# A change to a kernel

A Trainium2 kernel in Tile for eight cores. Each change is traced through the code before it is run; then its result is given, and at the end why.

## The inputs

From the reference program:

~~~python
D_MODEL = 1024
BATCH = 1
SEQ = 1024
DEPTH = 1
CONV_DIM = D_MODEL
CONV_KERNEL = 31
POOL_DIM = D_MODEL
POOL_WINDOWS = (2, 4, 8, 16)
N_POOL_GROUPS = len(POOL_WINDOWS)
POOL_GROUP_DIM = POOL_DIM // N_POOL_GROUPS
POOL_OUT_GROUP_DIM = D_MODEL // N_POOL_GROUPS
D_FF = 2816
FFN_KERNEL = 3
IN_COLS = 2 * CONV_DIM + POOL_DIM + 2 * D_MODEL
EPS = 1e-6
kernel_name = "hybrid_gated_conformer_pool_block"
_drawn_inputs = setup_float32
def setup_float32(seed: int = 0) -> dict:
    key = jax.random.key(0)
    ks = jax.random.split(key, 20)
    f32 = jnp.float32
    nrm = lambda k, shape: jax.random.normal(k, shape, f32)
    L, D = DEPTH, D_MODEL
    return {
        "x": nrm(ks[0], (BATCH, SEQ, D)),
        "w_in": nrm(ks[1], (L, D, IN_COLS)) * D ** -0.5,
        "b_in": nrm(ks[2], (L, IN_COLS)) * 0.02,
        "conv_dw_w": nrm(ks[3], (L, CONV_KERNEL, CONV_DIM)) * CONV_KERNEL ** -0.5,
        "conv_dw_b": nrm(ks[4], (L, CONV_DIM)) * 0.02,
        "conv_ln_g": 1.0 + 0.05 * nrm(ks[5], (L, CONV_DIM)),
        "conv_ln_b": 0.02 * nrm(ks[6], (L, CONV_DIM)),
        "conv_w_out": nrm(ks[7], (L, CONV_DIM, D)) * CONV_DIM ** -0.5,
        "pool_w": nrm(ks[8], (L, N_POOL_GROUPS, POOL_GROUP_DIM, POOL_OUT_GROUP_DIM)) * POOL_GROUP_DIM ** -0.5,
        "pool_scale": 1.0 + 0.05 * nrm(ks[9], (L, D)),
        "mix_w_out": nrm(ks[10], (L, D, D)) * D ** -0.5,
        "norm_mix": 1.0 + 0.05 * nrm(ks[11], (L, D)),
        "ffn_w_up": nrm(ks[12], (L, D, 2 * D_FF)) * D ** -0.5,
        "ffn_dw_w": nrm(ks[13], (L, FFN_KERNEL, 2 * D_FF)) * FFN_KERNEL ** -0.5,
        "ffn_dw_b": nrm(ks[14], (L, 2 * D_FF)) * 0.02,
        "ffn_w_down": nrm(ks[15], (L, D_FF, D)) * D_FF ** -0.5,
        "norm_ffn": 1.0 + 0.05 * nrm(ks[16], (L, D)),
        "norm_final": 1.0 + 0.05 * nrm(ks[17], (D,)),
    }
def setup_float32(seed=0):
    import zlib
    import numpy as np
    out = dict(_drawn_inputs(seed))
    spreads = {}
    factors = {'b_in': 6.445,
     'conv_dw_b': 4.413,
     'conv_ln_g': 2.858,
     'conv_ln_b': 8.0,
     'ffn_dw_b': 4.066,
     'pool_scale': 3.492,
     'norm_ffn': 2.711}
    for name, (base, spread) in spreads.items():
        noise = np.random.default_rng([zlib.crc32(name.encode()), seed]).standard_normal(out[name].shape)
        drawn = base * np.exp(spread * noise) if base else spread * noise
        out[name] = __import__('jax').numpy.asarray(drawn.astype(out[name].dtype))
    for name, factor in factors.items():
        out[name] = (out[name] * factor).astype(out[name].dtype)
    return out
def setup_inputs():
    return {k: jnp.asarray(v).astype(jnp.bfloat16) for k, v in setup_float32(0).items()}
~~~

## The kernel

This version passes the check below.

~~~python
import concourse.bass as bass
from concourse import mybir
from concourse.libnrt import CoreAddress, get_dma_mask_from_physical, logical_to_physical_core_id
BF = mybir.dt.bfloat16
F32 = mybir.dt.float32
ACT = mybir.ActivationFunctionType
ALU = mybir.AluOpType
ENG = mybir.EngineType
GROUPS = [list(range(8))]
EPS = 1e-6
T = 1024
D = 1024
KW = 31
NS = 34
FM = 256
FX = 384
F0X = 2048
XA = 212
XB = 924
F = 2816
KG = [(0,), (1,), (2,), (3,), (4, 5), (6, 7)]
XG = [[(0, 4), (1, 5), (2, 6, 3, 7)], [(0, 4, 1, 5), (2, 6, 3, 7)]]
XI = [{k: (g, ks.index(k)) for g, ks in enumerate(gs) for k in ks} for gs in XG]
XK = [0, 4, 1, 5, 2, 6, 3, 7]
KI = {k: (g, ks.index(k)) for g, ks in enumerate(KG) for k in ks}
MESH = ("core_a", "core_b", "hbm")
def input_shard_spec():
    return {
        "conv_dw_w": (None, None, MESH),
        "conv_dw_b": (None, MESH),
    }
def kernel(tc, ins, outs):
    with (
        tc.sbuf_pool(name="sb", bufs=1) as sb,
        tc.sbuf_pool(name="wk", bufs=2) as wk,
        tc.manual_schedule(),
    ):
        with tc.psum_pool(name="pacc", bufs=1) as pacc, tc.psum_pool(name="ps", bufs=5) as psp:
            _body(tc, tc.nc, ins, outs[0], sb, wk, psp, pacc)
def _body(tc, nc, ins, out, sb, wk, psp, pacc):
    def bank(shape, name, dt=F32):
        return psp.tile(shape, dt, tag="ps", name=name)
    epsx = sb.tile([128, 2], F32, name="epsx")
    nc.vector.memset(epsx[:, 0:1], D * EPS)
    nc.vector.memset(epsx[:, 1:2], EPS)
    dum = sb.tile([128, 8], F32, name="dum")
    def preload(func, col, src=None):
        src = epsx[:, 0:1] if src is None else src
        p = src.shape[0]
        nc.scalar.activation(dum[0:p, col:col + 1], src, func, scale=0.0, bias=epsx[0:p, 0:1])
    xo = sb.tile([128, D], BF, name="xo")
    w_in = ins["w_in"][0].rearrange("(k p) n -> p k n", p=128)
    w_own = [sb.tile([128, 8, 128], BF, name=f"wown{j}") for j in range(3)]
    va0 = sb.tile([8, 128], BF, name="va0")
    va1 = sb.tile([6, 128], BF, name="va1")
    cw = sb.tile([KW, 128], BF, name="cw")
    b3 = ins["b_in"][0, 0:3072].rearrange("(j r p) -> j r p", r=8, p=128)
    b2 = ins["b_in"][0, 3072:5120].rearrange("(r j p) -> r j p", r=8, p=128)
    for arm in tc.SwitchCoreId([ENG.SP], n=128):
        rank = arm.logical % 8
        for c in (0, 512):
            nc.sync.dma_start(out=xo[:, c:c + 512], in_=ins["x"][0, 128 * rank:128 * rank + 128, c:c + 512])
        nc.sync.dma_start(out=va0[:], in_=ins["norm_mix"][0].rearrange("(k p) -> k p", p=128))
        for j in (1, 0):
            c = 128 * rank + 1024 * j
            for k in (0, 4):
                nc.sync.dma_start(out=w_own[j][:, k:k + 4, :], in_=w_in[:, k:k + 4, c:c + 128])
        nc.sync.dma_start(out=va1[0:3, :], in_=b3[:, rank, :])
        nc.sync.dma_start(out=va1[3:5, :], in_=b2[rank, :, :])
        nc.sync.dma_start(out=va1[5:6, :], in_=ins["conv_dw_b"][:])
        nc.sync.dma_start(out=cw[:], in_=ins["conv_dw_w"][0])
    preload(ACT.Sqrt, 0)
    wz = sb.tile([128, 512], BF, name="wz")
    nc.vector.memset(wz[:], 0.0)
    def keep_warm(n, name):
        pw = bank([128, 512], name)
        for _ in range(n):
            nc.tensor.matmul(pw[:], lhsT=wz[:, 0:128], rhs=wz[:], start=True, stop=True)
    keep_warm(7, "ps_k0")
    pid_s = nc.sync.partition_id()
    par_s = pid_s % 2
    def load_w(j):
        nc.sync.dma_start(out=w_own[j][:], in_=w_in[:, :, bass.ds(pid_s * 128 + j * 1024, 128)])
    ident = sb.tile([128, 128], BF, name="ident")
    nc.gpsimd.memset(ident[:], 0.0)
    nc.gpsimd.affine_select(
        out=ident[:], in_=ident[:], compare_op=ALU.not_equal, fill=1.0, base=0,
        pattern=[[-1, 128]], channel_multiplier=1,
    )
    ident32 = sb.tile([128, 128], BF, name="ident32")
    nc.vector.tensor_scalar_mul(ident32[:], ident[:], 32.0)
    identp = sb.tile([128, 128], BF, name="identp")
    nc.vector.tensor_scalar_mul(
        identp[:].rearrange("p (s q m) -> p s q m", s=2, q=4),
        ident[:].rearrange("p (s m q) -> p s q m", s=2, q=4), 32.0,
    )
    hT = [sb.tile([128, 8, len(ks), 128], BF, name=f"hT{g}", tag=f"hT{g}") for g, ks in enumerate(KG)]
    u4 = sb.tile([128, 4, 264], BF, name="u4")
    nc.gpsimd.memset(u4[:, :, 0:8], 0.0)
    snd_p = sb.tile([128, 8, 2, 80], BF, name="snd_p")
    snd_u = sb.tile([128, 8, 128], BF, name="snd_u")
    snd_g = sb.tile([128, 8, 2, 128], BF, name="snd_g", tag="go1")
    rcv_p = sb.tile([128, 8, 2, 80], BF, name="rcv_p")
    rcv_u = sb.tile([128, 8, 128], BF, name="rcv_u")
    rcv_g = sb.tile([128, 8, 2, 128], BF, name="rcv_g", tag="pa1")
    nc.gpsimd.memset(snd_p[:, 0, 0, 0:16], 0.0)
    et = sb.tile([128, 4, NS, 32], BF, name="et", tag="et")
    va_t = sb.tile([128, 8], F32, name="va_t")
    va_b = sb.tile([128, 6], F32, name="va_b")
    va_q = sb.tile([128, 4, 2], F32, name="va_q")
    va_r = sb.tile([6, 4, 4, 32], BF, name="va_r")
    def to_columns(dst, src, n):
        pt = bank([128, 64], "ps_t", BF)
        nc.tensor.transpose(pt[:, 0:n], src[0:n, :], ident[0:n, 0:n])
        nc.vector.tensor_copy(dst[:, 0:n], pt[:, 0:n])
    def norm_send(cc, src, ssum, rest, gcol, hs, dst, sems, nm, after=lambda: None):
        sr = sb.tile([128, 2], F32, name=f"sr{nm}")
        nc.scalar.activation(sr[:, 0:1], ssum, ACT.Sqrt, bias=rest)
        nc.vector.reciprocal(sr[:, 1:2], sr[:, 0:1])
        dt = sb.tile([128, 128], BF, name=f"diag{nm}")
        nc.vector.tensor_scalar_mul(dt[:], identp[:], sr[:, 1:2])
        after()
        pss = []
        for ks in KG:
            ps = pss[-1][:, 1:2, :] if ks == (3,) else bank([128, 2, 128], "ps_x")[:]
            for i, k in enumerate(ks):
                nc.tensor.matmul(
                    ps[:, i, :], lhsT=src[:, 128 * k:128 * k + 128], rhs=dt[:], start=True, stop=True
                )
            pss.append(ps)
        for g, ks in enumerate(KG):
            for i, k in enumerate(ks):
                if g % 2 == 0:
                    nc.vector.tensor_scalar_mul(hs[g][:, i, :], pss[g][:, i, :], gcol(k))
                else:
                    nc.scalar.activation(hs[g][:, i, :], pss[g][:, i, :], ACT.Copy, scale=gcol(k))
            cc.remote_dma_broadcast_einops(
                dst[g][:], hs[g][:], remote_sem=sems[g], repeat="R p k t -> S p R k t"
            )
        for g in range(len(KG)):
            cc.wait_inc(sems[g], 16, acquire=[dst[g][:]])
    def rhs_h(k, h):
        return hT[KI[k][0]][:, 4 * h:4 * h + 4, KI[k][1], :]
    def proj(lhs, h, name, mid=None, at=0):
        ps = bank([128, 512], name)
        for k in range(8):
            if k == at and mid:
                mid()
            nc.tensor.matmul(ps[:], lhsT=lhs(k), rhs=rhs_h(k, h), start=(k == 0), stop=(k == 7))
        return ps
    def rhs_q(k, q):
        t = hT[KI[k][0]][:, :, KI[k][1], :]
        return t.rearrange("p r (s q m) -> p r s q m", s=2, q=4)[:, :, :, q, :]
    def by_phase(ps):
        return ps[:].rearrange("p (s q m) -> p s q m", s=8, q=4)
    def in_order(dst):
        return dst.rearrange("p s (m q) -> p s q m", q=4)
    def uout(g, pg, pv):
        sg = wk.tile([128, 256], BF, name="sg", tag="sg")
        nc.scalar.activation(sg[:], pg, ACT.Sigmoid, bias=va_q[:, g, 1:2])
        nc.vector.scalar_tensor_tensor(
            out=u4[:, g, 8:264], in0=pv, scalar=va_q[:, g, 0:1], in1=sg[:], op0=ALU.add, op1=ALU.mult,
        )
    cwr = sb.tile([KW, 4, 4, 32], BF, name="cwr")
    rev = sb.tile([KW, 39], BF, name="rev")
    nc.gpsimd.memset(rev[:], 0.0)
    nc.gpsimd.affine_select(
        out=rev[:], in_=rev[:], compare_op=ALU.not_equal, fill=1.0, base=-33,
        pattern=[[1, 39]], channel_multiplier=1,
    )
    mk = sb.tile([128, 32], BF, name="mk")
    nc.gpsimd.tensor_tensor(mk[:], ident[:, 0:32], ident[:, 32:64], ALU.add)
    nc.gpsimd.tensor_tensor(mk[:], mk[:], ident[:, 64:96], ALU.add)
    nc.gpsimd.tensor_tensor(mk[:], mk[:], ident[:, 96:128], ALU.add)
    def build_taps():
        ps = bank([128, 5, 41], "ps_w")
        nc.tensor.matmul(ps[:, 4, 0:6], lhsT=va1[:], rhs=ident[0:6, 0:6], start=True, stop=True)
        for g in range(4):
            nc.tensor.matmul(
                ps[:, g, 0:39], lhsT=cwr[:, g, :, :].rearrange("k q c -> k (q c)"), rhs=rev[:],
                start=True, stop=True,
            )
            nc.tensor.matmul(
                ps[:, g, 39:41], lhsT=va_r[:, g, :, :].rearrange("k q c -> k (q c)"), rhs=ident[0:6, 0:2],
                start=True, stop=True,
            )
        wt = sb.tile([128, 4, NS], F32, name="wt")
        for q in range(4):
            sl = slice(32 * q, 32 * q + 32)
            nc.vector.tensor_copy(wt[sl, :, :], ps[sl, 0:4, 3 - q:3 - q + NS])
        nc.vector.tensor_copy(va_q[:], ps[:, 0:4, 39:41])
        nc.vector.tensor_copy(va_b[:], ps[:, 4, 0:6])
        for g in range(4):
            (nc.gpsimd if g < 2 else nc.vector).tensor_tensor(
                et[:, g, :, :], mk[:].unsqueeze(1).to_broadcast([128, NS, 32]),
                wt[:, g, :].unsqueeze(2).to_broadcast([128, NS, 32]), ALU.mult,
            )
    def conv(p0, p1):
        ps = bank([128, p1 - p0, 256], "ps_c")
        for p in range(p0, p1):
            n = 9 - p // 2
            for j in range(n):
                for g in range(4):
                    nc.tensor.matmul(
                        ps[32 * g:32 * g + 32, p - p0, :], lhsT=et[:, g, 4 * j + p, :],
                        rhs=u4[:, g, 8 - j:264 - j], start=(j == 0 and p == p0), stop=(j == n - 1),
                        skip_group_check=True,
                    )
        for p in range(p0, p1):
            dst = snd_u[:].rearrange("c s (x m p) -> c p x s m", x=2, p=4)[:, p]
            src = ps[:, p - p0, :].rearrange("c (x s m) -> c x s m", x=2, s=8)
            if p % 2:
                nc.vector.tensor_scalar_add(dst, src, va_b[:, 5:6])
            else:
                nc.scalar.activation(dst, src, ACT.Identity, bias=va_b[:, 5:6])
    sums = []
    sumt = sb.tile([128, 3200], F32, name="sumt", tag="sumt")
    rcv_pf = rcv_p[:].rearrange("p r x t -> p (r x) t")
    def pool_sum(g):
        prev = sums[g - 1] if g else rcv_pf
        sh = 1 << g
        n = 16 - 4 * g
        lo = 2 * sh - 1
        o = (0, 1280, 2240, 2880)[g]
        cur = sumt[:, o:o + n * 80].rearrange("p (n t) -> p n t", n=n)
        off = 0 if g == 0 else 4
        for eng, a, b in ((nc.vector, 0, 8), (nc.gpsimd, 8, 16)) if g == 0 else ((nc.gpsimd, 0, n),):
            eng.tensor_tensor(
                cur[:, a:b, lo:80], prev[:, off + a:off + b, lo:80], prev[:, off + a:off + b, lo - sh:80 - sh], ALU.add
            )
        sums.append(cur)
    def pool_fix():
        for g in range(4):
            nc.gpsimd.tensor_tensor(
                sums[g][:, 0:3:2, 16:32], sums[g][:, 0:3:2, 16:32],
                cor[:, g, :].unsqueeze(1).to_broadcast([128, 2, 16]), ALU.mult
            )
    def pool_out(g):
        nc.vector.scalar_tensor_tensor(
            out=pooled[:, 2 * g:2 * g + 2, :].rearrange("p r (x t) -> p (r x) t", x=2),
            in0=sums[g][:, 0:4, 16:80], scalar=1.0 / (2 << g),
            in1=rcv_pf[:, 4 * g:4 * g + 4, 16:80], op0=ALU.mult, op1=ALU.subtract,
        )
    with tc.collective(
        replica_groups=GROUPS, shared_outs=[t[:] for t in hT] + [rcv_p[:], rcv_u[:], rcv_g[:]], sems=9
    ) as cc:
        ss = sb.tile([128, 6], F32, name="ss")
        nc.vector.memset(ss[:, 4:5], D * EPS)
        junk = wk.tile([128, D], BF, name="junk", tag="junk")
        for i, (a, m, b) in enumerate(((0, XA, 512), (512, XB, D))):
            nc.scalar.activation(junk[:, a:m], xo[:, a:m], ACT.Square, accum_out=ss[:, 1 - i:2 - i])
            nc.vector.scalar_tensor_tensor(
                out=junk[:, m:b], in0=xo[:, m:b], scalar=1.0, in1=xo[:, m:b], op0=ALU.mult, op1=ALU.mult,
                accum_out=ss[:, 2 + i:3 + i],
            )
        nc.vector.tensor_reduce(out=ss[:, 5:6], in_=ss[:, 1:5], op=ALU.add, axis=mybir.AxisListType.X)
        hs0 = [sb.tile([128, len(ks), 128], BF, name=f"hsa{g}", tag=f"hs{g}") for g, ks in enumerate(KG)]
        norm_send(cc, xo, ss[:, 0:1], ss[:, 5:6], lambda k: va_t[:, k:k + 1], hs0, hT, cc.sems[0:6], "a",
                  after=lambda: to_columns(va_t, va0, 8))
        preload(ACT.Sigmoid, 1, hs0[5][:, 1, 0:1])
        nc.vector.tensor_copy(
            cwr[:], cw[:].rearrange("k (g c) -> k g c", g=4).unsqueeze(2).to_broadcast([KW, 4, 4, 32])
        )
        nc.vector.tensor_copy(
            va_r[:], va1[:].rearrange("k (g c) -> k g c", g=4).unsqueeze(2).to_broadcast([6, 4, 4, 32])
        )
        identf = sb.tile([128, 128], F32, name="identf")
        nc.vector.tensor_copy(identf[:], ident[:])
        pairf = sb.tile([128, 128], F32, name="pairf")
        for i in range(2):
            nc.vector.tensor_tensor(pairf[:, 64 * i:64 * i + 64], identf[:, 0:64], identf[:, 64:128], ALU.add)
        quadf = sb.tile([128, 4, 32], F32, name="quadf")
        nc.vector.tensor_copy(quadf[:], mk[:].unsqueeze(1).to_broadcast([128, 4, 32]))
        onesm = sb.tile([128, 128], BF, name="onesm")
        nc.vector.memset(onesm[:], 1.0 / 1024.0)
        onesf = sb.tile([128, 128], F32, name="onesf")
        nc.vector.memset(onesf[:], 1.0)
        nhalf = sb.tile([128, 2], F32, name="nhalf")
        nc.vector.memset(nhalf[:], -0.5)
        corr = sb.tile([128, 8, 4, 16], F32, name="corr")
        io = sb.tile([128, 16], F32, name="io")
        nc.gpsimd.iota(io[:], pattern=[[1, 16]], base=1, channel_multiplier=0, allow_small_or_imprecise_dtypes=True)
        nc.vector.memset(corr[:], 1.0)
        for g in range(4):
            w = float(2 << g)
            nc.vector.tensor_scalar(corr[:, 0, g, :], io[:], w, 1.0 / w, op0=ALU.min, op1=ALU.mult)
        nc.vector.reciprocal(corr[:, 0, :, :], corr[:, 0, :, :])
        pid_v = nc.vector.partition_id()
        cor = sb.tile([128, 4, 16], F32, name="cor")
        nc.vector.tensor_copy(cor[:], corr[:, bass.ds(pid_v, 1), :, :].rearrange("p o g t -> p (o g) t"))
        hm4 = sb.tile([128, 4], F32, name="hm4")
        nc.vector.memset(hm4[:], 1.0)
        nc.vector.memset(hm4[:, 0:1], 0.0)
        hm = sb.tile([128, 2], F32, name="hm")
        nc.vector.tensor_copy(hm[:, 0:1], hm4[:, bass.ds(pid_v // 2, 1)])
        nc.vector.tensor_scalar(hm[:, 1:2], hm[:, 0:1], -1.0, 1.0, op0=ALU.mult, op1=ALU.add)
        keep_warm(3, "ps_k1")
        vb = sb.tile([24, 128], BF, name="vb")
        w_gab = sb.tile([128, 8, 256], BF, name="w_gab", tag="go0")
        w_p = sb.tile([128, 4, 2, 256], BF, name="w_p", tag="pa0")
        ps_b = sb.tile([128, D], BF, name="ps_b")
        w_u = sb.tile([128, 8, 2, FM], BF, name="w_u")
        vf = sb.tile([4, 2, FM + FX], BF, name="vf")
        gfr = sb.tile([128, 512], BF, name="gfr")
        xe = sb.tile([128, 512], BF, name="xe")
        xq = sb.tile([128, 2, 256], BF, name="xq")
        nc.gpsimd.tensor_copy(w_own[2][0:1, 0, 0:1], hT[1][0:1, 7, 0, 0:1])
        load_w(2)
        nc.sync.dma_start(out=w_gab[:], in_=w_in[:, :, bass.ds(pid_s * 256 + 3072, 256)])
        for i, n in enumerate(("conv_ln_g", "conv_ln_b", "norm_ffn")):
            nc.sync.dma_start(out=vb[8 * i:8 * i + 8, :], in_=ins[n][0].rearrange("(k p) -> k p", p=128))
        def load_full(t, name, parts, which):
            v = ins[name][0].rearrange("(k p) n -> p k n", p=128)
            n = 8 // parts
            for h in which:
                nc.sync.dma_start(out=t[:, n * h:n * h + n, :], in_=v[:, n * h:n * h + n, :])
        nc.sync.dma_start(out=w_p[:], in_=ins["pool_w"][0].rearrange("g (k p) n -> p g k n", p=128))
        nc.sync.dma_start(out=ps_b[:], in_=ins["pool_scale"][0:1, :].to_broadcast([128, D]))
        def load_gain():
            for e in range(2):
                nc.sync.dma_start(
                    out=gfr[64 * e:64 * e + 64, :],
                    in_=ins["norm_final"][512 * e:512 * e + 512].unsqueeze(0).to_broadcast([64, 512]),
                )
        def load_rows():
            for e in range(2):
                nc.sync.dma_start(
                    out=xe[64 * e:64 * e + 64, :],
                    in_=ins["x"][0, bass.ds(pid_s * 64, 64), 512 * e:512 * e + 512],
                )
            for c in range(4):
                nc.sync.dma_start(
                    out=xq[32 * c:32 * c + 32, :, :],
                    in_=ins["x"][0, bass.ds(pid_s * 64 + 512, 64), 256 * c:256 * c + 256].rearrange(
                        "(t b) n -> t b n", b=2
                    ),
                )
        w_o = sb.tile([128, 8, D], BF, name="w_o", tag="w_o")
        load_full(w_o, "conv_w_out", 4, range(4))
        w_m = sb.tile([128, 8, D], BF, name="w_m", tag="w_m")
        up_v = ins["ffn_w_up"][0].rearrange("(k p) n -> p k n", p=128)
        def load_up(part):
            k, j = 4 * (part // 2), part % 2
            nc.sync.dma_start(out=w_u[:, k:k + 4, j, :], in_=up_v[:, k:k + 4, bass.ds(pid_s * FM + F * j, FM)])
        def load_taps():
            for j in range(2):
                for c0, cols in ((0, bass.ds(pid_s * FM + F * j, FM)), (FM, bass.ds(par_s * FX + F0X + F * j, FX))):
                    n = FX if c0 else FM
                    nc.sync.dma_start(out=vf[0:3, j, c0:c0 + n], in_=ins["ffn_dw_w"][0, :, cols])
                    nc.sync.dma_start(out=vf[3:4, j, c0:c0 + n], in_=ins["ffn_dw_b"][:, cols])
        def load_ffn():
            for j in range(2):
                nc.sync.dma_start(out=w_x[:, :, j, :], in_=up_v[:, :, bass.ds(par_s * FX + F0X + F * j, FX)])
        pgv = [[bank([128, 2, 256], "ps_gv") for b in range(2)] for j in range(2)]
        for k in range(8):
            for j in (1, 0):
                for g in range(4):
                    for q in range(4):
                        nc.tensor.matmul(
                            pgv[j][g // 2][32 * q:32 * q + 32, g % 2, :], lhsT=w_own[j][:, k, 32 * g:32 * g + 32],
                            rhs=rhs_q(k, q), start=(k == 0 and g % 2 == 0), stop=(k == 7), skip_group_check=True,
                        )
            if k == 2:
                build_taps()
        for g in range(4):
            uout(g, pgv[1][g // 2][:, g % 2, :], pgv[0][g // 2][:, g % 2, :])
        def pool_in(h):
            pp = proj(lambda k: w_own[2][:, k, :], h, "ps_p")
            nc.scalar.activation(
                in_order(snd_p[:, :, h, 16:80]), by_phase(pp), ACT.Identity, bias=va_b[:, 2:3]
            )
        pool_in(0)
        vb_t = sb.tile([128, 24], F32, name="vb_t")
        to_columns(vb_t, vb, 24)
        vb_c = sb.tile([128, 24], BF, name="vb_c")
        nc.vector.tensor_copy(vb_c[:], vb_t[:])
        lnw = sb.tile([128, 2, 8, 128], BF, name="lnw")
        nc.gpsimd.tensor_copy(
            lnw[:].rearrange("p a k t -> p (a k) t"), vb_c[:, 0:16].unsqueeze(2).to_broadcast([128, 16, 128])
        )
        nc.vector.tensor_tensor(
            w_p[:], w_p[:],
            ps_b[:].rearrange("p (g n) -> p g n", g=4).unsqueeze(2).to_broadcast([128, 4, 2, 256]), ALU.mult,
        )
        conv(0, 2)
        conv(2, 3)
        conv(3, 4)
        nc.vector.memset(w_m[0:1, 0, 0:1], 0.0)
        load_full(w_m, "mix_w_out", 4, range(1))
        cc.remote_dma_broadcast_einops(
            rcv_u[:], snd_u[:], remote_sem=cc.sems[6], rearrange="R p S f -> S p R f"
        )
        cc.wait_inc(cc.sems[6], 16, acquire=[rcv_u[:]])
        pool_in(1)
        sq = sb.tile([128, 8, 128], BF, name="sq", tag="sq")
        nc.vector.tensor_tensor(sq[:], rcv_u[:], rcv_u[:], ALU.mult)
        nc.vector.tensor_copy(w_m[0:1, 2, 0:1], sq[0:1, 7, 127:128])
        load_full(w_m, "mix_w_out", 4, range(1, 4))
        load_rows()
        load_up(0)
        load_up(1)
        nc.vector.tensor_copy(snd_p[:, 1:8, :, 0:16], snd_p[:, 0:7, :, 64:80])
        nc.vector.tensor_copy(snd_p[:, 0, 1, 0:16], snd_p[:, 7, 0, 64:80])
        cc.remote_dma_broadcast_einops(
            rcv_p[:].rearrange("p r x t -> p r (x t)"), snd_p[:].rearrange("p s x t -> p s (x t)"),
            remote_sem=cc.sems[8], rearrange="R p S f -> S p R f",
        )
        cc.wait_inc(cc.sems[8], 16, acquire=[rcv_p[:]])
        def gab(j, h, mid=None, at=6):
            ps = proj(lambda k: w_gab[:, k, 128 * j:128 * j + 128], h, "ps_g", mid, at)
            nc.scalar.activation(
                in_order(snd_g[:, :, j, 64 * h:64 * h + 64]), by_phase(ps),
                ACT.Sigmoid, bias=va_b[:, 3 + j:4 + j],
            )
        pmean = bank([128, 128], "ps_s")
        pst = bank([128, 2], "ps_s")
        def means():
            for k in range(8):
                nc.tensor.matmul(pmean[:], lhsT=onesm[:], rhs=rcv_u[:, k, :], start=(k == 0), stop=(k == 7))
            for k in range(8):
                nc.tensor.matmul(
                    pst[:, 0:1], lhsT=rcv_u[:, k, :], rhs=onesm[:, 0:1], start=(k == 0), stop=(k == 7)
                )
        gab(0, 0, means, 2)
        cen = sb.tile([128, 8, 128], BF, name="cen")
        nc.vector.tensor_tensor(
            cen[:], rcv_u[:], pmean[:].unsqueeze(1).to_broadcast([128, 8, 128]), ALU.subtract
        )
        nc.vector.tensor_tensor(cen[:], cen[:], lnw[:, 0, :, :], ALU.mult)
        def square_sums():
            for k in range(8):
                nc.tensor.matmul(pst[:, 1:2], lhsT=sq[:, k, :], rhs=onesm[:, 0:1], start=(k == 0), stop=(k == 7))
        gab(0, 1, square_sums, 0)
        st = sb.tile([128, 6], F32, name="st")
        nc.vector.tensor_copy(st[:, 0:2], pst[:])
        nc.vector.tensor_tensor(st[:, 2:3], st[:, 0:1], st[:, 0:1], ALU.mult)
        nc.vector.tensor_tensor(st[:, 3:4], st[:, 1:2], st[:, 2:3], ALU.subtract)
        nc.vector.tensor_scalar(st[:, 3:4], st[:, 3:4], 0.0, EPS, op0=ALU.max, op1=ALU.add)
        nc.gpsimd.tensor_tensor(st[:, 4:5], st[:, 3:4], nhalf[:, 0:1], ALU.pow)
        for g in range(4):
            pool_sum(g)
        pool_fix()
        dln = sb.tile([128, 128], F32, name="dln")
        nc.vector.tensor_scalar_mul(dln[:], identf[:], st[:, 4:5])
        lnr = []
        def ln_row():
            lnr.append(bank([128, 128], "ps_l"))
            nc.tensor.matmul(lnr[0][:], lhsT=onesf[:], rhs=dln[:], start=True, stop=True)
        gab(1, 0, ln_row, 0)
        pln = lnr[0]
        z = sb.tile([128, 8, 128], BF, name="z")
        sz = sb.tile([128, 8, 128], BF, name="sz", tag="sz")
        def silu_in(h):
            c = slice(4 * h, 4 * h + 4)
            nc.vector.tensor_tensor(
                z[:, c, :], cen[:, c, :], pln[:].unsqueeze(1).to_broadcast([128, 4, 128]), ALU.mult
            )
            nc.vector.tensor_tensor(z[:, c, :], z[:, c, :], lnw[:, 1, c, :], ALU.add)
            nc.scalar.activation(sz[:, c, :], z[:, c, :], ACT.Sigmoid)
        silu_in(0)
        silu_in(1)
        gab(1, 1)
        cc.remote_dma_broadcast_einops(
            rcv_g[:], snd_g[:], remote_sem=cc.sems[7], rearrange="R p S j f -> S p R j f"
        )
        cc.wait_inc(cc.sems[7], 16, acquire=[rcv_g[:]])
    for h in range(2):
        c = slice(4 * h, 4 * h + 4)
        nc.vector.tensor_tensor(z[:, c, :], z[:, c, :], sz[:, c, :], ALU.mult)
    pooled = sb.tile([128, 8, 128], BF, name="pooled")
    for g in range(4):
        pool_out(g)
    w_x = sb.tile([128, 8, 2, FX], BF, name="w_x", tag="sumt")
    nc.scalar.copy(w_u[0:1, 4, 0, 0:1], snd_g[0:1, 7, 1, 127:128])
    preload(ACT.Sqrt, 2, sz[:, 7, 0:1])
    load_taps()
    for part in range(2, 4):
        load_up(part)
    load_ffn()
    load_gain()
    pm = [pacc.tile([128, 512], F32, name=f"ps_m{i}") for i in range(3)]
    def acc(xh, b):
        return pm[2][:, 256 * xh:256 * xh + 256] if b else pm[xh][:, 0:256]
    def add_x(xh):
        for b in range(2):
            nc.tensor.matmul(
                acc(xh, b), lhsT=ident[:], rhs=xq[:, b, :] if xh else xe[:, 256 * b:256 * b + 256],
                start=(xh == 0), stop=False,
                skip_group_check=True,
            )
    def halves(xh, b, lhs, rhs, first=False):
        n = 32 if xh else 64
        for e in range(128 // n):
            c = 256 * e if xh else 512 * e + 256 * b
            nc.tensor.matmul(
                acc(xh, b)[n * e:n * e + n, :], lhsT=lhs[:, b:64:2] if xh else lhs, rhs=rhs(c, c + 256),
                start=first, stop=False, skip_group_check=True,
            )
    gv = rcv_g[:].rearrange("p r j t -> p (r j) t")
    mg = sb.tile([128, 8, 128], BF, name="mg")
    pa = [bank([128, 4, 128], "ps_a") for _ in range(2)]
    def conv_out(q, kh):
        for oo in range(4):
            o = 4 * q + oo
            for k in range(4 * kh, 4 * kh + 4):
                nc.tensor.matmul(
                    pa[q][:, oo, :], lhsT=w_o[:, k, 128 * o:128 * o + 128], rhs=z[:, k, :],
                    start=(k == 0 and oo == 0), stop=(k == 7), skip_group_check=True,
                )
    def gate_a(q):
        t1 = wk.tile([128, 4, 128], BF, name="t1", tag="t1")
        nc.vector.tensor_tensor(t1[:], pa[q][:], gv[:, 4 * q:4 * q + 4, :], ALU.mult)
        return t1
    def pool_mm(q):
        pb = bank([128, 4, 128], "ps_b")
        for oo in range(4):
            o = 4 * q + oo
            g = o // 2
            for k in range(2):
                nc.tensor.matmul(
                    pb[:, oo, :], lhsT=w_p[:, g, k, 128 * (o % 2):128 * (o % 2) + 128],
                    rhs=pooled[:, 2 * g + k, :], start=(k == 0), stop=(k == 1),
                )
        t2 = wk.tile([128, 4, 128], BF, name="t2", tag="t2")
        nc.vector.tensor_tensor(t2[:], pb[:], gv[:, 8 + 4 * q:12 + 4 * q, :], ALU.mult)
        return t2
    conv_out(0, 0)
    conv_out(1, 0)
    conv_out(0, 1)
    t1a = gate_a(0)
    t2a = pool_mm(0)
    nc.vector.tensor_tensor(mg[:, 0:4, :], t1a[:], t2a[:], ALU.add)
    t2b = pool_mm(1)
    conv_out(1, 1)
    t1b = wk.tile([128, 4, 128], BF, name="t1", tag="t1")
    for o in (0, 2):
        nc.vector.tensor_tensor(t1b[:, o:o + 2, :], pa[1][:, o:o + 2, :], gv[:, 4 + o:6 + o, :], ALU.mult)
        nc.vector.tensor_tensor(mg[:, 4 + o:6 + o, :], t1b[:, o:o + 2, :], t2b[:, o:o + 2, :], ALU.add)
    def mix(xh, b, ks):
        for k in ks:
            halves(
                xh, b, mg[:, k, 64 * xh:64 * xh + 64], lambda c0, c1: w_m[:, k, c0:c1], xh == 1 and b == 0 and k == 0
            )
    x1b = sb.tile([128, 2, 512], BF, name="x1b")
    s2 = sb.tile([128, 4], F32, name="s2")
    hg = [[sb.tile([128, 8, len(ks), 64], BF, name=f"hg{xh}{g}") for g, ks in enumerate(gs)] for xh, gs in enumerate(XG)]
    hs1 = [[sb.tile([128, len(ks), 64], BF, name=f"hsb{xh}{g}") for g, ks in enumerate(gs)] for xh, gs in enumerate(XG)]
    gcol = vb_t[:, 16:24].rearrange("p (e c) -> p c e", e=2)
    rr = sb.tile([128, 2, 2, 64], F32, name="rr")
    gt = sb.tile([128, 512], F32, name="gt")
    gt_h = (
        gt[:].rearrange("p (c e t) -> p c e t", c=4, e=2),
        gt[:].rearrange("p (c e t) -> p c e t", c=4, e=4),
    )
    gcol_h = (gcol, vb_t[:, 16:24].rearrange("p (e c) -> p c e", c=2))
    turned = {}
    def row_sums(xh, b, s):
        junk = wk.tile([128, 256], BF, name="junk2", tag="junk")
        nc.scalar.activation(junk[:], acc(xh, b), ACT.Square, accum_out=s[:, 2 * xh + b:2 * xh + b + 1])
    def keep_rows(xh, b):
        row_sums(xh, b, s2)
        nc.vector.tensor_copy(x1b[:, xh, 256 * b:256 * b + 256], acc(xh, b))
    def row_root(xh):
        pn = pm[xh][:, 256:320]
        for b in range(2):
            nc.tensor.matmul(
                pn[:, 32 * b:32 * b + 32] if xh else pn,
                lhsT=s2[:, 2 * xh + b:2 * xh + b + 1].to_broadcast([128, 128]),
                rhs=quadf[:, 0, :] if xh else pairf[:, 0:64],
                start=False, stop=(b == 1), skip_group_check=True,
            )
        nc.scalar.activation(rr[:, xh, 0, :], pn, ACT.Sqrt, bias=epsx[:, 1:2], scale=1.0 / D)
    def inv_root(xh):
        nc.vector.reciprocal(rr[:, xh, 1, :], rr[:, xh, 0, :])
    def turn(xh, b):
        if b == 0:
            turned[xh] = bank([128, 4, 128], "ps_x")
        for c in range(2 * b, 2 * b + 2):
            nc.tensor.matmul(
                turned[xh][:, c, :], lhsT=x1b[:, xh, 128 * c:128 * c + 128], rhs=ident[:], start=True, stop=True
            )
    def gain(xh, b):
        e = 4 if xh else 2
        gc = gcol_h[xh] if xh else gcol[:, 2 * b:2 * b + 2, :]
        nc.vector.tensor_tensor(
            gt_h[xh][:, 2 * b:2 * b + 2, :, :],
            turned[xh][:, 2 * b:2 * b + 2, :].rearrange("p c (e t) -> p c e t", e=e),
            gc.unsqueeze(3).to_broadcast([128, 2, e, 128 // e]), ALU.mult,
        )
    def send_h(cc, xh, g, s0):
        ks = XG[xh][g]
        n = len(ks)
        if xh:
            for b in range(2):
                nc.vector.tensor_tensor(
                    hs1[1][g][:].rearrange("p (c h) (t b) -> p c h b t", c=2, b=2)[:, :, :, b, :],
                    gt_h[1][:, 2 * b:2 * b + 2, g:4:2, :],
                    rr[:, 1, 1, 32 * b:32 * b + 32].unsqueeze(1).unsqueeze(1).to_broadcast([128, 2, 2, 32]), ALU.mult,
                )
        else:
            nc.vector.tensor_tensor(
                hs1[0][g][:], gt_h[0][:, ks[0]:ks[0] + n // 2, :, :].rearrange("p c e t -> p (c e) t"),
                rr[:, 0, 1, :].unsqueeze(1).to_broadcast([128, n, 64]), ALU.mult,
            )
        cc.remote_dma_broadcast_einops(
            hg[xh][g][:], hs1[xh][g][:], remote_sem=cc.sems[s0 + g], repeat="R p k t -> S p R k t"
        )
    add_x(0)
    mix(0, 0, range(4))
    mix(0, 1, range(4))
    mix(0, 0, range(4, 8))
    keep_rows(0, 0)
    mix(0, 1, range(4, 8))
    keep_rows(0, 1)
    mix(1, 0, range(4))
    hq = sb.tile([128, 8, 2, 130], BF, name="hq", tag="et")
    def up_mm(ps, j, f, h, i):
        k = XK[i]
        if h is None:
            nc.tensor.matmul(
                ps[:, 0:260], lhsT=w_x[:, k, j, 128 * f:128 * f + 128], rhs=hq[:, i, :, :].rearrange("p s t -> p (s t)"),
                start=(i == 0), stop=(i == 7),
            )
        else:
            g, c = XI[h][k]
            nc.tensor.matmul(
                ps[:], lhsT=w_u[:, k, j, 128 * f:128 * f + 128], rhs=hg[h][g][:, :, c, :],
                start=(i == 0), stop=(i == 7),
            )
    half = lambda h: [(j, f, h) for f in range(2) for j in range(2)]
    first = half(0)
    with tc.collective(replica_groups=GROUPS, shared_outs=[t[:] for ts in hg for t in ts], sems=5) as cc:
        row_root(0)
        turn(0, 0)
        gain(0, 0)
        mix(1, 1, range(4))
        turn(0, 1)
        inv_root(0)
        send_h(cc, 0, 0, 0)
        send_h(cc, 0, 1, 0)
        gain(0, 1)
        send_h(cc, 0, 2, 0)
        mix(1, 0, range(4, 8))
        add_x(1)
        keep_rows(1, 0)
        mix(1, 1, range(4, 8))
        keep_rows(1, 1)
        pt = bank([128, 10, 4], "ps_t", BF)
        vf_t = sb.tile([128, 10, 4], F32, name="vf_t")
        for f in range(5):
            for j in range(2):
                nc.tensor.transpose(pt[:, 2 * f + j, :], vf[:, j, 128 * f:128 * f + 128], ident[0:4, 0:4])
        nc.vector.tensor_copy(vf_t[:], pt[:])
        turn(1, 0)
        gain(1, 0)
        for g in range(3):
            cc.wait_inc(cc.sems[g], 16, acquire=[hg[0][g][:]])
        pss = {g: bank([128, 512], "ps_u") for g in first}
        for g in first[:2]:
            up_mm(pss[g], *g, 0)
        row_root(1)
        turn(1, 1)
        for g in first[2:]:
            up_mm(pss[g], *g, 0)
        gain(1, 1)
        inv_root(1)
        send_h(cc, 1, 0, 3)
        send_h(cc, 1, 1, 3)
        for g in range(3, 5):
            cc.wait_inc(cc.sems[g], 16, acquire=[hg[1][g - 3][:]])
    preload(ACT.Gelu_apprx_tanh, 3, rr[:, 1, 0, 0:1])
    wd_v = ins["ffn_w_down"][0, 0:F0X, :].rearrange("(r f p) n -> f p r n", f=2, p=128)
    w_d0 = [sb.tile([128, len(ks), D], BF, name=f"wd0{g}", tag=f"hT{g}") for g, ks in enumerate(KG)]
    w_d1 = sb.tile([128, 8, D], BF, name="wd1", tag="w_m")
    w_dx = sb.tile([128, 6, D], BF, name="wdx")
    nc.vector.tensor_copy(w_d0[0][0:1, 0, 0:1], hg[1][0][0:1, 7, 3, 0:1])
    for g, ks in enumerate(KG):
        nc.sync.dma_start(out=w_d0[g][:], in_=wd_v[0, :, ks[0]:ks[-1] + 1, :])
    for r in range(0, 8, 4):
        nc.sync.dma_start(out=w_d1[:, r:r + 4, :], in_=wd_v[1, :, r:r + 4, :])
    def load_wdx():
        nc.vector.tensor_copy(w_dx[0:1, 0, 0:1], act[1][0:1, 0, 7, 0:1])
        for i, off in enumerate((par_s * FX + F0X, par_s * (-FX) + (F0X + FX))):
            nc.sync.dma_start(
                out=w_dx[:, 3 * i:3 * i + 3, :],
                in_=ins["ffn_w_down"][0, bass.ds(off, FX), :].rearrange("(x p) n -> p x n", p=128),
            )
    def wd(f, r, a, b):
        if f == 0:
            return w_d0[KI[r][0]][:, KI[r][1], a:b]
        return w_d1[:, r, a:b] if f == 1 else w_dx[:, r, a:b]
    def gather_pair():
        prev, own = bass.ds((pid_v // 2 * 2 + 7) % 8, 1), bass.ds(pid_v // 2 * 2, 2)
        o = 0
        for xh in range(2):
            for g, ks in enumerate(XG[xh]):
                k = slice(o % 8, o % 8 + len(ks))
                o += len(ks)
                t = hg[xh][g]
                nc.vector.tensor_copy(
                    hq[:, k, xh, 2:130].rearrange("p k (r t) -> p r k t", r=2), t[:, own, :, :]
                )
                last = t[:, prev, :, 62:64].rearrange("p o k t -> p (o k) t")
                if xh == 0:
                    nc.vector.tensor_scalar_mul(hq[:, k, 0, 0:2], last, hm[:, 0:1])
                    nc.vector.tensor_scalar_mul(hq[:, k, 1, 0:2], t[:, 7, :, 62:64], hm[:, 1:2])
                else:
                    nc.vector.scalar_tensor_tensor(
                        out=hq[:, k, 1, 0:2], in0=last, scalar=hm[:, 0:1], in1=hq[:, k, 1, 0:2],
                        op0=ALU.mult, op1=ALU.add,
                    )
    act = [sb.tile([128, 2, 8, 64], BF, name=f"act{f}", tag=("sq", "sz")[f]) for f in range(2)]
    acts = [sb.tile([128, 2, 8, 64], BF, name=f"acts{f}", tag=("go0", "go1")[f]) for f in range(2)]
    actx = sb.tile([128, 2, 3, 2, 64], BF, name="actx", tag="u_ph")
    actl = sb.tile([128, 3, 2, 64], BF, name="actl", tag="pa1")
    actp = sb.tile([128, 3, 2, 64], BF, name="actp")
    ubt = sb.tile([128, 4 * (2 + T) + 6 * 260], BF, name="ubt", tag="w_o")
    def ub(j, f, h):
        if h is None:
            c = 4 * (2 + T) + (3 * j + f) * 260
            return ubt[:, c:c + 260]
        c = (2 * j + f) * (2 + T)
        return ubt[:, c:c + 2 + T]
    for j in range(2):
        for f in range(2):
            nc.gpsimd.memset(ub(j, f, 0)[:, 0:2], 0.0)
    def conv3(ps, j, f, h):
        row = 2 * (f + (2 if h is None else 0)) + j
        col = lambda q: vf_t[:, row, q:q + 1]
        b = ub(j, f, h)
        yt = wk.tile([128, 512], F32, name="y", tag="y", bufs=3)
        yb = wk.tile([128, 512], BF, name="yb", tag="yb", bufs=4)
        if h is None:
            y, yo = (t[:, 0:256].rearrange("p (s t) -> p s t", s=2) for t in (yt, yb))
            b = b.rearrange("p (s t) -> p s t", s=2)
            nc.scalar.copy(ub(j, f, h), ps[:, 0:260])
            src = ps[:, 0:260].rearrange("p (s t) -> p s t", s=2)[:, :, 2:130]
            taps = [b[:, :, q:q + 128] for q in range(2)]
        else:
            t0 = 512 * h
            y, yo, src = yt[:], yb[:], ps[:]
            nc.scalar.copy(b[:, t0 + 2:t0 + 514], ps[:])
            taps = [b[:, t0 + q:t0 + q + 512] for q in range(2)]
        nc.scalar.activation(y, src, ACT.Identity, scale=col(2), bias=col(3))
        nc.vector.scalar_tensor_tensor(out=y, in0=taps[1], scalar=col(1), in1=y, op0=ALU.mult, op1=ALU.add)
        nc.vector.scalar_tensor_tensor(out=yo, in0=taps[0], scalar=col(0), in1=y, op0=ALU.mult, op1=ALU.add)
        done[j, f, h] = yb
    order = first + [(j, f, None) for f in range(3) for j in range(2)] + half(1)
    done = {}
    for i in range(1, 4):
        for g in first:
            up_mm(pss[g], *g, i)
    for g in first:
        for i in range(4, 8):
            up_mm(pss[g], *g, i)
    gather_pair()
    def gelu_gate(f, h):
        n = 256 if h is None else 512
        ge = wk.tile([128, 512], BF, name="ge", tag="ge")
        nc.scalar.activation(ge[:, 0:n], done[0, f, h][:, 0:n], ACT.Gelu_apprx_tanh)
        if h is None:
            nc.vector.tensor_tensor(
                actx[:, :, f, :, :].rearrange("p d s t -> p s d t"),
                ge[:, 0:n].rearrange("p (s d t) -> p s d t", s=2, d=2),
                done[1, f, h][:, 0:n].rearrange("p (s d t) -> p s d t", s=2, d=2), ALU.mult,
            )
            return
        eng = nc.gpsimd if h == 0 else nc.vector
        eng.tensor_tensor(act[f][:, h, :, :].rearrange("p s t -> p (s t)"), ge[:], done[1, f, h][:], ALU.mult)
        cc.remote_dma_broadcast_einops(
            acts[f][:, h, :, :], act[f][:, h, :, :], remote_sem=cc.sems[2 * h + f], rearrange="R p S f -> S p R f"
        )
    def own_act(cc):
        nc.vector.tensor_copy(
            actl[:], actx[:, bass.ds(pid_v % 2, 1), :, :, :].rearrange("p o f s t -> p (o f) s t")
        )
        for f in range(2):
            cc.wait_inc(cc.sems[f], 16, acquire=[acts[f][:, 0, :, :]])
        for arm in tc.SwitchCoreId([ENG.Pool], n=128):
            rank, node = arm.logical % 8, arm.node_id_4
            peer = logical_to_physical_core_id(arm.logical - rank + (rank ^ 1), node)
            to = CoreAddress.from_physical(peer)
            cc.remote_dma(
                actp[:], actx[:, (rank ^ 1) % 2, :, :, :], remote_sem=cc.sems[4], pid=to.pnc, routing_id=to.rid,
                dma_engine_mask=get_dma_mask_from_physical(arm.pa.phys, peer),
            )
            cc.wait_inc(
                cc.sems[4], get_dma_mask_from_physical(peer, arm.pa.phys).bit_count(), acquire=[actp[:]]
            )
    s3 = sb.tile([128, 10], F32, name="s3")
    g32 = sb.tile([128, 512], BF, name="g32", tag="z")
    nc.gpsimd.tensor_scalar_mul(g32[:], gfr[:], 32.0)
    g32q = sb.tile([128, 256], BF, name="g32q")
    for c in range(4):
        p, n = slice(32 * c, 32 * c + 32), 256 * (c % 2)
        nc.gpsimd.tensor_copy(g32q[p, :], g32[p, n:n + 256])
    with tc.collective(
        replica_groups=GROUPS, shared_outs=[t[:] for t in acts] + [actp[:]], sems=5
    ) as cc:
        late = None
        for g in order:
            if g not in pss:
                pss[g] = bank([128, 512], "ps_u")
                for i in range(8):
                    up_mm(pss[g], *g, i)
            conv3(pss[g], *g)
            if late:
                gelu_gate(*late)
                if late == (1, 0):
                    load_wdx()
                if late == (2, None):
                    own_act(cc)
                late = None
            if g[0] == 1:
                late = g[1:]
        gelu_gate(*late)
        for f in range(2):
            cc.wait_inc(cc.sems[2 + f], 16, acquire=[acts[f][:, 1, :, :]])
    blocks = [(f, r) for f in range(3) for r in range(8 if f < 2 else 6)]
    def down(xh, b, which):
        for f, r in which:
            if f < 2:
                lhs = acts[f][:, xh, r, :]
            else:
                lhs = (actl if r < 3 else actp)[:, r % 3, xh, :]
            halves(xh, b, lhs, lambda c0, c1: wd(f, r, c0, c1))
    fin_a = sb.tile([128, 4, D], BF, name="fin_a", tag="w_o")
    fin_b = sb.tile([128, 2, 2, D], BF, name="fin_b", tag="w_u")
    x2g = sb.tile([128, 2, 512], BF, name="x2g", tag="pa0")
    yo = sb.tile([128, 2, 512], BF, name="yo", tag="x1b")
    rows_a = out[0, 0:512, :].rearrange("(i p) n -> p i n", p=128)
    rows_b = out[0, 512:1024, :].rearrange("(q b) n -> b q n", b=2)
    with tc.collective(replica_groups=GROUPS, shared_outs=[fin_a[:], fin_b[:]], sems=7) as cc:
        preload(ACT.Sqrt, 4, act[1][:, 1, 7, 0:1])
        cc.wait_entry_barrier(synchronizes=[fin_a[:], fin_b[:]])
        def send_out(i, own, pieces, store):
            for arm in tc.SwitchCoreId([ENG.Pool, ENG.SP], n=128):
                rank, node = arm.logical % 8, arm.node_id_4
                first = logical_to_physical_core_id(arm.logical - rank, node)
                to = CoreAddress.from_physical(first)
                if rank or not own:
                    for n, (dst, src) in enumerate(pieces(rank)):
                        cc.remote_dma(
                            dst, src, remote_sem=cc.sems[6 if own and rank // 4 and n > 1 else 2 * i + rank // 4], pid=to.pnc, routing_id=to.rid,
                            dma_engine_mask=get_dma_mask_from_physical(arm.pa.phys, first),
                        )
                if rank:
                    continue
                if own:
                    own()
                for h, r0, r1, sem, n, cols in (
                    ((0, 1, 4, 4, 4, None), (1, 4, 8, 5, 2, (0, 512)), (1, 4, 8, 6, 2, (512, 1024))) if own else
                    ((0, 0, 4, 2 * i, 4 if i else 2, None), (1, 4, 8, 2 * i + 1, 4 if i else 2, None))
                ):
                    arrivals = sum(
                        get_dma_mask_from_physical(
                            logical_to_physical_core_id(arm.logical + r, node), first
                        ).bit_count() for r in range(r0, r1)
                    )
                    store(h, cols, lambda part: cc.wait_inc(cc.sems[sem], arrivals * n, acquire=[part]))
        def norm_a():
            nc.vector.tensor_scalar_mul(yo[:, 0, :], x2g[:, 0, :], s3[:, 7:8])
            def pieces(rank):
                p = 64 * (rank % 2)
                return [
                    (fin_a[p:p + 64, rank // 2, 512 * e:512 * e + 512], yo[64 * e:64 * e + 64, 0, :])
                    for e in range(2)
                ]
            def store(h, cols, wait):
                wait(fin_a[:, 2 * h:2 * h + 2, :])
                nc.sync.dma_start(out=rows_a[:, 2 * h:2 * h + 2, :], in_=fin_a[:, 2 * h:2 * h + 2, :])
            send_out(0, None, pieces, store)
        def norm_b(b):
            y = yo[:, 1, 256 * b:256 * b + 256]
            x2 = x2g[:, 1, 256 * b:256 * b + 256]
            nc.vector.tensor_scalar_mul(y, x2, s3[:, 8 + b:9 + b])
            def own():
                for c in range(4):
                    nc.sync.dma_start(out=rows_b[1, 0:32, 256 * c:256 * c + 256], in_=y[32 * c:32 * c + 32, :])
            def store(h, cols, wait):
                r0 = 32 if b == 1 and h == 0 else 0
                c0, c1 = cols or (0, D)
                part = fin_b[r0:128, b, h, c0:c1]
                wait(part)
                nc.sync.dma_start(out=rows_b[b, 128 * h + r0:128 * h + 128, c0:c1], in_=part)
            def pieces(rank):
                p = 32 * (rank % 4)
                return [
                    (fin_b[p:p + 32, b, rank // 4, 256 * c:256 * c + 256], y[32 * c:32 * c + 32, :])
                    for c in range(4)
                ]
            send_out(1 + b, own if b else None, pieces, store)
        def sums_out(xh, b):
            c = slice(256 * b, 256 * b + 256)
            row_sums(xh, b, s3)
            if xh == 0 and b:
                nc.vector.tensor_tensor(s3[:, 0:1], s3[:, 0:1], s3[:, 1:2], ALU.add)
            nc.vector.tensor_tensor(x2g[:, xh, c], acc(xh, b), g32q[:] if xh else g32[:, c], ALU.mult)
        def root_out(xh, b):
            i = xh + b
            pn = pm[xh][:, 320 + b:321 + b]
            j = 2 * xh + b
            nc.tensor.matmul(
                pn, lhsT=quadf[:].rearrange("p a c -> p (a c)") if xh else pairf[:], rhs=s3[:, j:j + 1],
                start=False, stop=True, skip_group_check=True,
            )
            nc.scalar.activation(s3[:, 4 + i:5 + i], pn, ACT.Sqrt, bias=epsx[:, 0:1])
            nc.vector.reciprocal(s3[:, 7 + i:8 + i], s3[:, 4 + i:5 + i])
        for b in range(2):
            down(0, b, blocks)
            sums_out(0, b)
        down(1, 0, blocks[:6])
        root_out(0, 0)
        norm_a()
        down(1, 0, blocks[6:])
        sums_out(1, 0)
        down(1, 1, blocks[:9])
        root_out(1, 0)
        norm_b(0)
        down(1, 1, blocks[9:])
        sums_out(1, 1)
        root_out(1, 1)
        norm_b(1)
~~~

## The check

Each version is built for the chip and then run in the instruction-level simulator with its race detector on. The run must end, and the outputs must be finite and agree with the reference within bounds. A version can fail by a data race, a semaphore race, a deadlock, NaN or inf, wrong values, a read of memory that it has not written, or a refusal by the build. The simulator fills memory that was never written with NaN and refuses most reads of bytes that still belong to an earlier tile. Tile gives a tile its slot at its first write; tiles of one tag take their slots in the order in which the code first writes them, while other ready work may be reordered; a deadlock over slots is found when the kernel is built.

## Change 1, to the kernel above

~~~diff
--- before.py
+++ after.py
@@ -392,6 +392,10 @@
         )
         cc.wait_inc(cc.sems[6], 16, acquire=[rcv_u[:]])
         pool_in(1)
+        us = sb.tile([128, 7, 128], BF, name="us")
+        nc.vector.tensor_tensor(us[:, 0:4, :], rcv_u[:, 0:4, :], rcv_u[:, 4:8, :], ALU.add)
+        nc.vector.tensor_tensor(us[:, 4:6, :], us[:, 0:2, :], us[:, 2:4, :], ALU.add)
+        nc.vector.tensor_tensor(us[:, 6, :], us[:, 4, :], us[:, 5, :], ALU.add)
         sq = sb.tile([128, 8, 128], BF, name="sq", tag="sq")
         nc.vector.tensor_tensor(sq[:], rcv_u[:], rcv_u[:], ALU.mult)
         nc.vector.tensor_copy(w_m[0:1, 2, 0:1], sq[0:1, 7, 127:128])
@@ -415,13 +419,9 @@
         pmean = bank([128, 128], "ps_s")
         pst = bank([128, 2], "ps_s")
         def means():
-            for k in range(8):
-                nc.tensor.matmul(pmean[:], lhsT=onesm[:], rhs=rcv_u[:, k, :], start=(k == 0), stop=(k == 7))
-            for k in range(8):
-                nc.tensor.matmul(
-                    pst[:, 0:1], lhsT=rcv_u[:, k, :], rhs=onesm[:, 0:1], start=(k == 0), stop=(k == 7)
-                )
-        gab(0, 0, means, 2)
+            nc.tensor.matmul(pmean[:], lhsT=onesm[:], rhs=us[:, 6, :], start=True, stop=True)
+            nc.tensor.matmul(pst[:, 0:1], lhsT=us[:, 6, :], rhs=onesm[:, 0:1], start=True, stop=True)
+        gab(0, 0, means, 3)
         cen = sb.tile([128, 8, 128], BF, name="cen")
         nc.vector.tensor_tensor(
             cen[:], rcv_u[:], pmean[:].unsqueeze(1).to_broadcast([128, 8, 128]), ALU.subtract
@@ -446,19 +446,20 @@
         def ln_row():
             lnr.append(bank([128, 128], "ps_l"))
             nc.tensor.matmul(lnr[0][:], lhsT=onesf[:], rhs=dln[:], start=True, stop=True)
-        gab(1, 0, ln_row, 0)
-        pln = lnr[0]
         z = sb.tile([128, 8, 128], BF, name="z")
         sz = sb.tile([128, 8, 128], BF, name="sz", tag="sz")
         def silu_in(h):
             c = slice(4 * h, 4 * h + 4)
             nc.vector.tensor_tensor(
-                z[:, c, :], cen[:, c, :], pln[:].unsqueeze(1).to_broadcast([128, 4, 128]), ALU.mult
+                z[:, c, :], cen[:, c, :], lnr[0][:].unsqueeze(1).to_broadcast([128, 4, 128]), ALU.mult
             )
             nc.vector.tensor_tensor(z[:, c, :], z[:, c, :], lnw[:, 1, c, :], ALU.add)
             nc.scalar.activation(sz[:, c, :], z[:, c, :], ACT.Sigmoid)
-        silu_in(0)
-        silu_in(1)
+        def ln_in():
+            ln_row()
+            silu_in(0)
+            silu_in(1)
+        gab(1, 0, ln_in, 0)
         gab(1, 1)
         cc.remote_dma_broadcast_einops(
             rcv_g[:], snd_g[:], remote_sem=cc.sems[7], rearrange="R p S j f -> S p R j f"
~~~

### Trace

1. Hunks in order.
 (a) A new tile `us = sb.tile([128, 7, 128], BF, name="us")` has its own tag in `sb` (bufs=1). Three VectorE adds over `rcv_u` fill it.
 (b) `means()` shrinks from sixteen matmuls to two, reading `us[:, 6, :]`. It writes the same `pmean` and `pst` banks, and its place in `gab(0, 0, ...)` moves from k=2 to k=3.
 (c) `silu_in(0)` and `silu_in(1)` move into `ln_in`, which runs at k=0 of `gab(1, 0, ...)`. `pln` becomes `lnr[0]`. No semaphore count changes.

2. Hunk (a), indices. `us[:, 0:4] = rcv_u[:, 0:4] + rcv_u[:, 4:8]` gives four pair sums. `us[:, 4:6] = us[:, 0:2] + us[:, 2:4]` gives r0+r4+r2+r6 and r1+r5+r3+r7. `us[:, 6]` is the sum of those two, so all eight blocks are counted once. No output overlaps its own inputs. Both inputs start at partition 0, so the Trainium skill's different-quadrant hang does not arise, and bf16 in SBUF is legal for VectorE.

3. Hunk (a), ordering. The first reader of `rcv_u` is now the first add, after `cc.wait_inc(cc.sems[6], 16, acquire=[rcv_u[:]])`. Can the second add read stale pair sums? The Trainium skill says that VectorE's drain does not protect a same-engine read after write and that a semaphore does. Tile tracks these accesses by tile and emits that wait. `us` has no other writer and no tag partner, so the reads at k=3 are tracked in the same way.

4. Hunk (a), precision. Three levels of bf16 rounding enter each `us[:, 6, :]` element. With per-element spread s, the block sum is about 2.8s, and its rounding error is of the order of 0.005s to 0.01s. Summing 128 such independent errors and scaling by 1/1024 leaves about 0.0001s in the mean. That is far below the bf16 rounding of `cen`. The square sums still use `sq`. Values are not a concern.

5. Hunk (a), space. The tile adds 7·128·2 = 1792 bytes per partition. The kernel holds many large tiles, so the total is formed in bytes per partition, each tile rounded up to 32 and each tag taken at its largest tile.
 - epsx, dum 64; xo 2048; wown 6144; va0, va1, cw 768; wz 1024; ident, ident32, identp 768. Running total 10816.
 - hT0–5 (same sizes as wd0) 16384; u4 2112; snd_p 2560; snd_u 2048; go1 4096; rcv_p 2560; rcv_u 2048; pa1 4096; et 8704. Running total 55424.
 - va_t, va_b, va_q, va_r 1120; cwr 1024; rev 96; mk 64; wt 544; sumt 12800 (w_x is 12288); sr 32; diag 256; ss 32; hs0–5 2048. Running total 73440.
 - identf, pairf, quadf, onesm, onesf, nhalf 2336; corr 2048; io 64; cor 256; hm4, hm 64; vb 256; go0 4096; pa0 4096; ps_b 2048; w_u 8192; vf 2560; gfr, xe, xq 3072. Running total 102528.
 - w_o 16384; w_m 16384; vb_t, vb_c 160; lnw 4096; sq, sz 4096; cen 2048; st 32; dln 512; z 2048; pooled 2048; mg 2048; x1b 2048. Running total 154432.
 - s2 32; hg 16384; hsb 2048; rr 1024; gt 2048; vf_t 160; w_dx 12288; actx 1536; actp 768; s3 64; g32q 512. Running total 191296.
 - wk: sg 1024, junk 4096, t1 2048, t2 2048, y 3·2048 = 6144, yb 4·1024 = 4096, ge 2048, in all 21504. Total 212800.

6. The limit. The Trainium skill gives 224 KiB active per partition less 16 KiB of DMA-descriptor scratch, about 208 KiB, that is 212992 bytes. The earlier version leaves 212992 − 212800 = 192 bytes, which agrees with its passing. With `us` the total is 212800 + 1792 = 214592, which is 1600 bytes over.

7. Can anything absorb the excess? `us` has no `tag=` argument and no tag partner, so it shares no slot. Both SBUF pools stay open across all of `_body`, so no pool closes and frees bytes. The removed lines in hunks (b) and (c) drop no SBUF tile; `z` and `sz` are the same tiles declared a little earlier. The only doubt is the exact usable figure, which the skill gives as approximate. With the scratch at 16 KiB, the allocation does not fit.

8. Hunk (b), PSUM. `pmean` and `pst` are separate `bank(...)` tiles. `matmul(pst[:, 0:1], ..., start=True, stop=True)` completes column 0. Later `square_sums` starts column 1 with `start=(k == 0)`, which clears the bank's written bits but not its data, and nothing accumulates into column 0 afterwards. Slot order in the five `ps` buffers is unchanged: the `ps_g` tile is first written at k=0, then `pmean` and `pst`, now one trip later. The [128,128]×[128,128] and [128,128]×[128,1] operands agree in shape.

9. Hunk (c), order. In `proj`, `mid()` runs before the k=0 matmul. So `lnr[0]` is first written before the `ps_g` tile, as before. `lnr[0]` exists when `silu_in` names it, and no remaining line uses `pln`. On ScalarE, the two sigmoids now precede the `gab(1, 0)` activation. They wait on VectorE, which waits on the `ln_row` matmul, which waits on `dln`, which comes from `st[:, 4:5]`. None of these waits on the `gab(1, 0)` activation, whose bank simply stays held a little longer. No cycle forms.

10. Weighing. The arithmetic, bank use and engine order all close. The space sum does not: 1792 new bytes meet 192 free bytes. An allocation failure is met at build time, before any simulated instruction. The forecast is a refusal by the build for lack of SBUF space. The remaining uncertainty is the precise usable limit and slot padding.

Verdict before the run: the build refuses it (chance of passing: 22 in 100).

### Result

The version was refused by the build.

~~~text
ValueError: Not enough space for pool "wk" with 21 kb per partition, max_allocated=0 in MemoryType.SB. There was 19.28125 kb per partition left
Pool allocated at kernel.py:40
~~~

## Trying a fix

Steps 5 to 7 found it. The `wk` pool's 21 kb is 21504 bytes, against 19.28125 kb, or 19744 bytes, left: 1760 short. Without the 1792 bytes of `us`, 32 would be free. `us` therefore needs an existing slot; `z` is larger and first written after `means()` reads `us`.

~~~diff
--- before.py
+++ after.py
@@ -393,5 +393,5 @@
         cc.wait_inc(cc.sems[6], 16, acquire=[rcv_u[:]])
         pool_in(1)
-        us = sb.tile([128, 7, 128], BF, name="us")
+        us = sb.tile([128, 7, 128], BF, name="us", tag="z")
         nc.vector.tensor_tensor(us[:, 0:4, :], rcv_u[:, 0:4, :], rcv_u[:, 4:8, :], ALU.add)
         nc.vector.tensor_tensor(us[:, 4:6, :], us[:, 0:2, :], us[:, 2:4, :], ALU.add)
~~~

The slot of `z` holds 2048 bytes, so `us` adds none and 32 bytes stay free. First writes run `us`, `z`, `g32`. `z` needs `lnr[0]`, which follows from `pst` and so from the last reads of `us`; no slot cycle forms. The default tag of `z` is its name, as `g32` already assumes. The remaining risk is a fault hidden by the build error, such as in the moved `silu_in` calls or the bf16 sums, and looks small. Chance of passing: 90 in 100.

The patched version passed the check.

The run confirms that the build now finds room and that no second fault was hidden, in the simulator; the patched version was not run on a chip. The patch cures the fault and keeps the whole change. It gives up no overlap: `z` already waits, through `lnr[0]`, `dln`, `st` and `pst`, for the matmuls that read `us`. By the code, the slot of `pooled`, 2048 bytes and first written later, would also do; no run tested it.

## Why change 1 failed

The rule that decides the case is that the slots of all pools open together must fit in a partition; it comes from the message, and the Trainium skill's SBUF page supplies only the approximate 208 KiB. An SBUF tile without a `bufs=` or `offset=` of its own, in a pool with `bufs=1`, whose tag, given or by default, no other tile of the pool uses claims a slot of its own for as long as the pool is open. Before the change only a margin of 32 bytes kept these lines within the limit.

On a chip. The build refuses this version, so no program exists and nothing reaches a chip.

The trace in hindsight. The forecast was right, by the right cause; steps 5 to 7 decided it. The recount of the listed tiles again gives 191296 bytes for `sb` and 21504 for `wk`.

Step 6 is false in "The earlier version leaves 212992 − 212800 = 192 bytes" and "1600 bytes over". The message gives 32 bytes and 1760, since the space for these tiles is 191296 + 1792 + 19744 = 212832. Step 10 repeats the slip in "192 free bytes". Nothing printed shows what takes the other 160 bytes.

Step 7 named the usable figure as its doubt, and the message settles it. The patched version keeps the same adds, matmuls and moved calls, and its passing supports steps 2 to 4, 8 and 9 in the simulator.

To carry over. When a change adds a tile under a new tag, given or by default, to any pool of a nearly full kernel, add up every open pool in bytes with each tag counted `bufs` times, treat 208 KiB as approximate, and check whether an existing tag has a large enough slot whose other tiles are not live at the same time.
